# A change to a kernel

A Trainium2 kernel in raw Bass. Each change is traced through the code before it is run; then its result is given, and at the end why.

## The inputs

From the reference program:

~~~python
D_MODEL = 1024
BATCH = 1
SEQ = 256
DEPTH = 1
N_HEADS_ATTN = 8
HEAD_DIM = 64
ROPE_DIM = HEAD_DIM // 4
ROPE_THETA = 500000.0
N_HEADS_IDX = 8
IDX_DIM = 64
TOPK_MAX = 256
Q_BLOCK = 128
N_POOL_GROUPS = 4
POOL_GROUP_DIM = 64
POOL_WINDOWS = (2, 4, 8, 16)
N_MEM = 256
N_HEADS_MEM = 4
N_BRANCHES = 3
N_EXPERTS = 32
TOP_K = 4
D_EXPERT = D_MODEL
SWIGLU_ALPHA = 1.702
SWIGLU_LIMIT = 7.0
MOE_BLOCK = 128
EPS = 1e-6
ATTN_W = N_HEADS_ATTN * HEAD_DIM
POOL_W = N_POOL_GROUPS * POOL_GROUP_DIM
MEM_W = N_HEADS_MEM * HEAD_DIM
IDXQ_W = N_HEADS_IDX * IDX_DIM
IN_SPLITS = (ATTN_W, ATTN_W, ATTN_W, IDXQ_W, IDX_DIM, N_HEADS_IDX, POOL_W, MEM_W)
IN_W = sum(IN_SPLITS)
kernel_name = "hybrid_dsa_pool_memory_moe_block"
_drawn_inputs = setup_inputs
def setup_inputs(seed: int = 0) -> dict:
    key = jax.random.key(seed)
    ks = jax.random.split(key, 24)
    f32 = jnp.float32
    L = DEPTH
    def nrm(k, shape, fan_in):
        return jax.random.normal(k, shape, f32) * (fan_in ** -0.5)
    def gain(k, shape):
        return 1.0 + 0.05 * jax.random.normal(k, shape, f32)
    def bias(k, shape, s=0.02):
        return s * jax.random.normal(k, shape, f32)
    return {
        "x": jax.random.normal(ks[0], (BATCH, SEQ, D_MODEL), f32),
        "mem": jax.random.normal(ks[1], (BATCH, N_MEM, D_MODEL), f32),
        "norm_mix_g": gain(ks[2], (L, D_MODEL)),
        "w_in": nrm(ks[3], (L, D_MODEL, IN_W), D_MODEL),
        "w_gate": nrm(ks[4], (L, D_MODEL, N_BRANCHES * D_MODEL), D_MODEL),
        "b_gate": bias(ks[5], (L, N_BRANCHES * D_MODEL)),
        "w_proj_attn": nrm(ks[6], (L, ATTN_W, D_MODEL), ATTN_W),
        "w_proj_pool": nrm(ks[7], (L, POOL_W, D_MODEL), POOL_W),
        "w_proj_mem": nrm(ks[8], (L, MEM_W, D_MODEL), MEM_W),
        "pool_w_group": nrm(ks[9], (L, N_POOL_GROUPS, POOL_GROUP_DIM, POOL_GROUP_DIM), POOL_GROUP_DIM),
        "pool_scale": gain(ks[10], (L, POOL_W)),
        "mem_norm_g": gain(ks[11], (L, D_MODEL)),
        "w_mem_kv": nrm(ks[12], (L, D_MODEL, 2 * MEM_W), D_MODEL),
        "w_out": nrm(ks[13], (L, D_MODEL, D_MODEL), D_MODEL),
        "norm_ffn_g": gain(ks[14], (L, D_MODEL)),
        "w_router": nrm(ks[15], (L, D_MODEL, N_EXPERTS), D_MODEL),
        "b_router": bias(ks[16], (L, N_EXPERTS), 0.01),
        "w_up": nrm(ks[17], (L, N_EXPERTS, D_MODEL, 2 * D_EXPERT), D_MODEL),
        "b_up": bias(ks[18], (L, N_EXPERTS, 2 * D_EXPERT)),
        "w_down": nrm(ks[19], (L, N_EXPERTS, D_EXPERT, D_MODEL), D_EXPERT),
        "b_down": bias(ks[20], (L, N_EXPERTS, D_MODEL)),
        "norm_final_g": gain(ks[21], (D_MODEL,)),
    }
def setup_inputs(seed=0):
    import zlib
    import numpy as np
    out = dict(_drawn_inputs(seed))
    spreads = {}
    factors = {'b_gate': 3.714, 'mem_norm_g': 3.436, 'b_up': 5.587, 'b_down': 6.378}
    for name, (base, spread) in spreads.items():
        noise = np.random.default_rng([zlib.crc32(name.encode()), seed]).standard_normal(out[name].shape)
        drawn = base * np.exp(spread * noise) if base else spread * noise
        out[name] = __import__('jax').numpy.asarray(drawn.astype(out[name].dtype))
    for name, factor in factors.items():
        out[name] = (out[name] * factor).astype(out[name].dtype)
    return out
~~~

## The kernel

This version passes the check below. Parts that the changes do not touch are left out, as marked.

~~~python
from contextlib import ExitStack
import concourse.bass as bass
from concourse import mybir
F32 = mybir.dt.float32
BF16 = mybir.dt.bfloat16
F32R = mybir.dt.float32r
I32 = mybir.dt.int32
ALU = mybir.AluOpType
ACT = mybir.ActivationFunctionType
AX = mybir.AxisListType
P = 128
S = 256
B = S // P
D = 1024
KC = D // P
# ... lines 16 to 18 left out
MHEADS = 4
MPAIRS = MHEADS // 2
PAIRS = (MHEADS + HEADS) // 2
HD = 64
# ... lines 23 to 26 left out
NE = 32
# ... lines 28 to 32 left out
SLOTS = 64
MAX_ROUNDS = S // SLOTS
BIG = 3.0e38
TAKEN = -3.4e38
UNSEL = -1.0e30
C_Q, C_K, C_V, C_IQ, C_IK, C_IW, C_U, C_QM = 0, 512, 1024, 1536, 2048, 2112, 2120, 2376
# ... lines 39 to 44 stand in the diff
FRONT = ["A", "IQ", "Q", "K", "V", "QM", "KV", "G0", "G1", "G2", "G3", "G4", "G5", "PA", "PPM", "O0", "O1"]
UP_W = 2 * FE
UP_CHUNKS = D // P
DOWN_W = 2 * D
DOWN_SLOTS = FE // P // 2
# ... lines 50 to 75 left out
def psum_jobs():
    jobs = [("gains", "dve")]
# ... lines 78 to 84 left out
    jobs += [(("idx", h), "act") for h in range(IHEADS)]
    jobs += [("pool", "dve")]
    jobs += [(("V", b), "act") for b in range(B)] + [("mix", "dve")]
    jobs += [("qmT", "act"), ("kmT", "act"), ("vm", "act")]
    jobs += [(("qT", j), "act") for j in range(2)] + [(("kT", j), "act") for j in range(2)]
    jobs += [(("sc", n), "act") for n in range(2)]
    for m in range(PAIRS):
        jobs += [(("gate", 4 * m + i), "act") for i in range(2)]
        jobs += [(("pT", 2 * m + i), "act") for i in range(2)]
        if m + 1 < PAIRS:
            jobs += [(("sc", 2 * m + 2 + i), "act" if m + 1 < MPAIRS else "dve") for i in range(2)]
            jobs += [(("gate", 4 * m + 2 + i), "act") for i in range(2)] + [(("o", m), "dve")]
        else:
            jobs += [(("gate", 4 * m + 2), "act"), (("o", m), "dve"), (("gate", 4 * m + 3), "act")]
    for f in range(KC):
        jobs += [(("br", f, i), "mix") for i in range(3)]
# ... lines 101 to 107 stand in the diff
FILLED = {name: n + 1 for n, (name, _) in enumerate(JOBS)}
BANK = {name: n % 8 for n, (name, _) in enumerate(JOBS)}
OWNER = dict(JOBS)
EMPTIED = {}
for _o in ("act", "dve"):
    for _n, _name in enumerate([j for j, o in JOBS if o == _o]):
        EMPTIED[_name] = _n + 1
for _f in range(KC):
    for _n in range(3):
        EMPTIED["br", _f, _n] = _f + 1
LAST_USE = {"KV": FILLED["vm"]}
LAST_SPLIT = {name: n + 1 for n, (name, _, _) in enumerate(UNITS)}
def unit_read(u):
    name, kind, j = UNITS[u]
    if name in ("O0", "O1"):
        hf = int(name[1])
# ... lines 124 to 133 left out
def hybrid_layer_kernel(nc, x, mem, w_in, w_gate, w_proj_attn, w_proj_pool, w_proj_mem, gains, pool_w_group,
# ... lines 135 to 137 left out
    with ctx:
        def sb(name, shape, dt=F32):
            return ctx.enter_context(nc.sbuf_tensor(name, shape, dt))
        def sem(name):
            return ctx.enter_context(nc.semaphore(name))
# ... lines 143 to 148 left out
        h_s = sb("h_s", [P, B, D])
# ... lines 150 to 152 left out
        def at(name, shape, offset, dt=F32):
            return nc.alloc_sbuf_tensor_at(name, shape, dt, offset=offset)
        gm_at = nc.sbuf_base + (-nc.sbuf_base) % 32
        gm_area = sb("gm_area", [P, 3 * KC * S + B * D])
        gate_area = at("gate_area", [P, 3 * KC, S], gm_at)
# ... lines 158 to 170 left out
        my_area = sb("my_area", [P, KC * M + 6 * S + 2 * (P + S)])
# ... lines 172 to 176 left out
        misc = sb("misc", [P, 1536])
        pT_at = nc.sbuf_base + (-nc.sbuf_base) % 32
        pl_area = sb("pl_area", [P, 2 * S + PIECE_W])
        pT_s = at("pT_s", [P, 2, 2 * S], pT_at)
        ib_area = at("ib_area", [P, S + 2 * (P + S)], pT_at + 4096)
        wg_s = at("wg_s", [P, G // 2, HD], pT_at + 8192)
        causal = at("causal", [P, P], pT_at + 8704)
# ... lines 184 to 196 stand in the diff
        st = sb("st", [P, 32])
        eps_s = sb("eps_s", [P, 1])
        warm = sb("warm", [P, 1])
# ... lines 200 to 206 stand in the diff
        posm = sb("posm", [P, B, NE + 1])
        rounds_i = sb("rounds_i", [1, 1], I32)
        def view(area, start, *dims):
            n = 1
            for d in dims:
                n *= d
            flat = area[:].rearrange("p a b -> p (a b)") if len(area.shape) == 3 else area[:]
            flat = flat[:, start:start + n]
            if len(dims) == 2:
                return flat.rearrange("p (a b) -> p a b", a=dims[0])
            if len(dims) == 3:
                return flat.rearrange("p (a b c) -> p a b c", a=dims[0], b=dims[1])
            return flat
        iq_s = view(gate_area, 0, B, 512)
        q_s = view(gate_area, 1024, B, 512)
# ... lines 222 to 228 left out
        xn2 = xn_area
# ... lines 230 to 247 left out
        relu_s = lg_s
        mix_t = view(memT, 0, 2, S)
        x2T = memT
        b_rows = view(mem_s, 0, 512 + 256)
        b_split = [view(mem_s, 768 + 384 * i, 384).bitcast(BF16) for i in range(3)]
# ... lines 253 to 258 stand in the diff
        act_s = lin
        xeT = view(gate_area, 2048, KC // 2, P)
        actT = view(gate_area, 2560, KC // 2, P)
        sel_slot = view(gate_area, 3072, B, SLOTS)
        put = view(gate_area, 3200, B, P)
        putT = view(gate_area, 3456, B, P)
        hot = view(gate_area, 3712, SLOTS // 2).bitcast(BF16)
# ... lines 266 to 270 left out
        unused = xe_s.bitcast(BF16)
# ... lines 272 to 281 left out
        got_router = sem("got_router")
# ... lines 283 to 286 left out
        bank_filled = sem("bank_filled")
        act_emptied = sem("act_emptied")
        dve_emptied = sem("dve_emptied")
# ... lines 290 to 301 left out
        scaled = sem("scaled")
        roped = sem("roped")
        relu_used = sem("relu_used")
        max_ready = sem("max_ready")
        exp_ready = sem("exp_ready")
        p_ready = sem("p_ready")
# ... lines 308 to 313 stand in the diff
        weighted = sem("weighted")
        last_squares = sem("last_squares")
        g_final = sem("g_final")
        route_done = sem("route_done")
        dve_own = sem("dve_own")
# ... lines 319 to 345 left out
        def unit_views(u):
            name, kind, j = UNITS[u]
            cols = {"A": A_W, "QM": 256, "P": D}.get(name, 512)
# ... lines 349 to 366 left out
        def _(sp):
            for b in range(B):
                sp.dma_start(h_s[:, b, :], x[0, b * P:(b + 1) * P, :]).then_inc(got_x[b], 16)
# ... lines 370 to 378 left out
            for n, name in enumerate(FRONT):
                if n >= RING_SLOTS:
                    before_it = FRONT[n - RING_SLOTS]
                    if before_it in LAST_SPLIT:
                        sp.wait_ge(lo_ready, LAST_SPLIT[before_it])
                    else:
                        sp.wait_ge(bank_filled, LAST_USE[before_it])
                for ap, at in src[name]:
                    k, cols = ap.shape[1], ap.shape[2]
                    s = (n % RING_SLOTS) * RS + at
                    dst = ring[:, s:s + k * cols].rearrange("p (k n) -> p k n", n=cols)
                    sp.dma_start(dst, ap).then_inc(got_block[n % RING_SLOTS], 16)
                if name == "A":
# ... lines 392 to 398 stand in the diff
                              (br_s[:, 0, :], b_router.to_broadcast([P, NE])), (br_s[:, 1, :], b_router.to_broadcast([P, NE]))]
                    for dst, s in consts:
                        sp.dma_start(dst, s).then_inc(got_const, 16)
            def load(e, n, slot):
# ... lines 403 to 406 left out
                sp.dma_start(wslot[slot], src_w).then_inc(got_piece[slot], 16)
# ... lines 408 to 412 left out
            sp.wait_ge(bias_split, 1)
            for i in range(3):
                for q in range(4):
                    rows_of, row = slice(NE * q, NE * (q + 1)), slice(NE * i, NE * (i + 1))
                    sp.dma_start(b_part[row, 512 * q:512 * q + 512], b_split[i][rows_of, 0:512]).then_inc(got_parts, 16)
                    sp.dma_start(b_part[row, UP_W + 256 * q:UP_W + 256 * q + 256], b_split[i][rows_of, 512:768])\
                      .then_inc(got_parts, 16)
            sp.wait_ge(bank_filled, FILLED["o", PAIRS - 1])
            load(1, 0, 6)
            sp.wait_ge(act_emptied, EMPTIED["gate", 3 * KC - 1])
            load(1, 2, 8)
            load(1, 4, 10)
            sp.wait_ge(lo_ready, LAST_SPLIT["P"])
            load_over("PA")
            load_over("PPM")
            sp.wait_ge(got_parts, 24 * 16)
            sp.wait_ge(merged_lo_ready, KC)
            load(1, 1, 7)
            for name in ("O0", "O1"):
                sp.wait_ge(lo_ready, LAST_SPLIT[name])
                load_over(name)
# ... lines 434 to 440 stand in the diff
                for m in range(first, GROUP * PIECES):
                    sp.wait_ge(piece_used, n_group * (GROUP * PIECES) + PIECE_BEFORE[m] + 1)
                    load(e0 + m // PIECES, m % PIECES, SLOT_OF[m])
            load_group((0, 0), WSLOTS)
            with sp.Fori(1, NE // GROUP) as g:
                load_group((g * GROUP, g), 0)
            sp.wait_ge(route_done, 1)
            rounds = rounds_of(sp)
            with sp.If(rounds > 1):
                with sp.Fori(1, rounds) as r:
                    with sp.Fori(0, NE // GROUP) as g:
                        load_group((g * GROUP, r * (NE // GROUP) + g), 0)
            sp.wait_ge(glu_done, NE * rounds)
            sp.dma_start(gf_bc, norm_final_g.to_broadcast([P, D])).then_inc(got_late, 16)
            for n in range(2 * B):
                b, cols = n // 2, slice(n % 2 * 512, n % 2 * 512 + 512)
                sp.wait_ge(g_final, n + 1)
                sp.dma_start(out[0, b * P:(b + 1) * P, cols], fin[:, b, cols]).then_inc(stored, 16)
            sp.wait_ge(stored, 16 * 2 * B)
        @block.gpsimd
        def _(pool):
            nc.gpsimd.memset(ones[:], 1.0).then_inc(ones_set, 1)
# ... lines 463 to 467 left out
        def _(act):
            own = [0]
            def link(ins):
                own[0] += 1
                ins.then_inc(act_own, 1)
                act.wait_ge(act_own, own[0])
            act.dma_start(ident[:], ident_c).then_inc(got_ident, 16)
            act.dma_start(graw[0:gains.shape[0], :], gains).then_inc(got_gains, 16)
            def squares_of(src, at, b, unused=None):
                return nc.scalar.activation(view(gate_area, 2048 + 1024 * b, D) if unused is None else unused, src[:, b, :],
                                            ACT.Square, accum_out=st[:, at + b:at + b + 1])
# ... lines 479 to 481 left out
            def split(u):
                if u >= UNIT_SLOTS:
                    which, value = unit_read(u - UNIT_SLOTS)
                    act.wait_ge({"unit_used": unit_used, "bank_filled": bank_filled}[which], value)
# ... lines 486 to 491 left out
                nc.scalar.activation(hi, src, ACT.Copy).then_inc(hi_ready, 1)
# ... lines 493 to 499 left out
            def empty(name):
                act.wait_ge(bank_filled, FILLED[name])
                return bank(name)
            act.wait_ge(dve_emptied, EMPTIED["gains"])
# ... lines 504 to 520 left out
            def copy(name, dst, part=None):
                t = empty(name)
                src_ap = t if part is None else part(t)
                nc.scalar.activation(dst, src_ap, ACT.Copy).then_inc(act_emptied, 1)
# ... lines 525 to 539 left out
            for h in range(IHEADS):
# ... lines 541 to 543 left out
                nc.scalar.activation(relu_s[:, h % 2, :], t[:, 0:P + S], ACT.Relu, scale=HD ** -0.5)\
                  .then_inc(act_emptied, 1)
            split(19)
            nc.scalar.activation(warm[:], eps_s[:], ACT.Exp)
            act.wait_ge(bank_filled, FILLED["memT", 3])
# ... lines 549 to 559 left out
            act.dma_start(wr_s, rows(w_router[0])).then_inc(got_router, 16)
            copy("qmT", qmT, pair)
            act.wait_ge(bank_filled, FILLED["vm"])
# ... lines 563 to 569 left out
            def gate(m):
                t = empty(("gate", m))
                nc.scalar.activation(gates[:, m, :], t[:, 0:S], ACT.Tanh, bias=gate_b[:, m:m + 1], scale=0.5)\
                  .then_inc(act_emptied, 1)
# ... lines 574 to 576 left out
            def exps(n):
                act.wait_ge(max_ready, n + 1)
                if n >= 2:
                    act.wait_ge(bank_filled, FILLED["pT", n - 2])
                for b in range(B):
# ... lines 582 to 585 left out
                    ins = nc.scalar.activation(p_s[:, n % 2, b * S:b * S + w], src_ap, ACT.Exp,
                                               bias=sm[:, n % 2, b:b + 1], scale=HD ** -0.5,
                                               accum_out=sm[:, n % 2, 2 + b:3 + b])
                    if n < MHEADS and b == B - 1:
                        ins.then_inc(act_emptied, 1)
                        act.wait_ge(act_emptied, EMPTIED["sc", n])
# ... lines 592 to 594 left out
            def copy_pT(n):
                t = empty(("pT", n))
                if n >= 2:
                    act.wait_ge(bank_filled, FILLED["o", n // 2 - 1])
                if n < MHEADS:
                    nc.scalar.activation(pT_s[:, n % 2, :], t, ACT.Copy).then_inc(act_emptied, 1)
                else:
                    nc.scalar.activation(pT_s[:, n % 2, 0:S + P], t[:, 0:S + P], ACT.Copy).then_inc(act_emptied, 1)
            act.wait_ge(dve_emptied, EMPTIED["mix"])
# ... lines 604 to 618 left out
            act.wait_ge(bank_filled, FILLED["o", PAIRS - 1])
            act.dma_start(g2_bc, norm_ffn_g.to_broadcast([P, D])).then_inc(got_late, 16)
            for f in range(KC):
                split(P_UNIT + UNIT_SLOTS + f)
                act.wait_ge(merged_ready, f + 1)
                nc.scalar.activation(merged_hi[:, f, :], bank(("br", f, 0))[:, 0:S], ACT.Copy)\
                  .then_inc(merged_hi_ready, 1)
            for u in range(O_UNIT + UNIT_SLOTS, len(UNITS)):
                split(u)
            def copy_x2T(b, hf):
                t = empty(("x2T", b, hf))
                nc.scalar.activation(x2T[:, 4 * hf:4 * hf + 4, b * P:(b + 1) * P],
# ... lines 631 to 644 stand in the diff
            ins.then_inc(route_exp, 1)
            def copy_gathered(i):
                act.wait_ge(gathered, i + 1)
                nc.scalar.activation(xe_s, psum[:, XE_BANK, :], ACT.Copy).then_inc(xe_copied, 1)
            def copy_xeT(i):
                act.wait_ge(xe_turned, i + 1)
                nc.scalar.activation(xeT, psum[:, XET_BANK, :].rearrange("p (q c) -> p q c", c=P), ACT.Copy)\
# ... lines 652 to 656 left out
            with act.Fori(0, rounds) as r:
                with act.Fori(0, NE // GROUP) as g:
                    for u in range(GROUP):
# ... lines 660 to 665 left out
                        nc.scalar.activation(putT, psum[:, PUT_BANK, 0:B * P].rearrange("p (b c) -> p b c", b=B),
                                             ACT.Copy).then_inc(putT_ready, 1)
# ... lines 668 to 672 left out
                        nc.scalar.activation(y_s, psum[:, DOWN_BANK, :], ACT.Copy).then_inc(y_ready, 1)
            nc.scalar.activation(warm[:], eps_s[:], ACT.Sqrt)
            for b in range(B):
                act.wait_ge(added, 4 * NE * rounds + 2 * (b + 1))
                squares_of(h_s, 24, b).then_inc(last_squares, 1)
# ... lines 678 to 681 left out
        def _(dve):
            own = [0]
            def link(ins):
                own[0] += 1
                ins.then_inc(dve_own, 1)
                dve.wait_ge(dve_own, own[0])
            nc.vector.memset(eps_s[:], EPS).then_inc(got_eps, 1)
            def inverse_rms(at, count):
                dve.wait_ge(squares, count)
                nc.vector.reciprocal(st[:, at + 6:at + 8], st[:, at + 4:at + 6]).then_inc(inverse, 1)
                dve.wait_ge(inverse, count)
            def scale_rows(dst, src, at, count):
                inverse_rms(at, count)
                for b in range(B):
                    nc.vector.tensor_scalar(dst[:, b, :], src[:, b, :], st[:, at + 6 + b:at + 7 + b], None, ALU.mult)\
                      .then_inc(scaled, 1)
            def empty(name):
                dve.wait_ge(bank_filled, FILLED[name])
                return bank(name)
            t = empty("gains")
            nc.vector.tensor_copy(gT[:, 0:gains.shape[0]], t[:, 0:gains.shape[0]]).then_inc(dve_emptied, 1)
            scale_rows(xn_area, h_s, 0, 1)
            for j in range(4):
# ... lines 705 to 711 left out
                ins.then_inc(dve_emptied, 1)
            scale_rows(mem_s, mem_s, 8, 2)
            for b in range(B):
# ... lines 715 to 720 left out
                nc.vector.tensor_scalar(iw_s[:, b, :], t[:, o:o + IHEADS], IHEADS ** -0.5, None, ALU.mult)\
                  .then_inc(dve_emptied, 1)
                dve.wait_ge(dve_emptied, EMPTIED["A", b])
            rotated = [0]
            def rotate(t, b, heads):
# ... lines 726 to 733 left out
                nc.vector.tensor_tensor(v[:, :, 0:ROPE], c, s, ALU.add).then_inc(roped, 1)
# ... lines 735 to 739 left out
            for b in range(B):
                dve.wait_ge(act_emptied, EMPTIED["IQ", b])
                rotate(iq_s, b, HEADS)
            for j in range(4):
# ... lines 744 to 748 left out
                ins.then_inc(dve_emptied, 1)
            for b in range(B):
                dve.wait_ge(act_emptied, EMPTIED["Q", b])
                rotate(q_s, b, HEADS)
            for h in range(IHEADS):
                dve.wait_ge(act_emptied, EMPTIED["idx", h])
                for b in range(B):
                    cols = slice(b * P, P + b * S)
# ... lines 757 to 768 left out
            def take_top(b, first, n):
                cols = slice(b * P, P + b * S)
# ... lines 771 to 780 left out
            nc.vector.tensor_copy(pooledT, t.rearrange("p (g s) -> p g s", g=2)).then_inc(dve_emptied, 1)
            for b in range(B):
                dve.wait_ge(act_emptied, EMPTIED["K", b])
# ... lines 784 to 786 left out
            t = empty("mix")
            for c in range(2):
                ins = nc.vector.tensor_scalar(y_pool[:, c, :], t[:, c * S:(c + 1) * S],
                                              gT[:, 2 * KC + c:2 * KC + c + 1], None, ALU.mult)
            ins.then_inc(dve_emptied, 1)
            def bias_parts():
                dve.wait_ge(got_bias, 8 * 16)
                link(nc.vector.tensor_copy(b_split[0], b_rows))
                link(nc.vector.tensor_tensor(b_rows, b_rows, b_split[0], ALU.subtract))
# ... lines 796 to 802 stand in the diff
                    if n >= 2:
                        dve.wait_ge(p_ready, n - 1)
                    link(nc.vector.reduce_max(sm[:, n % 2, 4:6], t.rearrange("p (b s) -> p b s", b=B), AX.X))
                else:
                    t = empty(("sc", n))
                    dve.wait_ge(exp_ready, n - 1)
                    for b in range(B):
                        cols = slice(b * P, P + b * S)
                        ins = nc.vector.tensor_tensor(lg_s[:, n % 2, cols], t[:, cols], bias[:, cols], ALU.add)
                    ins.then_inc(dve_emptied, 1)
                    dve.wait_ge(dve_emptied, EMPTIED["sc", n])
                    for b in range(B):
                        cols = slice(b * P, P + b * S)
                        ins = nc.vector.reduce_max(sm[:, n % 2, 4 + b:5 + b], lg_s[:, n % 2, cols], AX.X)
                    link(ins)
# ... lines 818 to 827 left out
            def take_o(m):
                t = empty(("o", m))
                name, c = ("mem", m) if m < MPAIRS else ("attn", m - MPAIRS)
                hi, lo = (y[:, c, :] for y in y_parts[name])
                link(nc.vector.tensor_copy(hi, t[:, 0:S]))
                nc.vector.tensor_tensor(lo, t[:, 0:S], hi.bitcast(F32), ALU.subtract).then_inc(dve_emptied, 1)
# ... lines 834 to 838 left out
            for m in range(PAIRS):
                if m + 1 < PAIRS:
                    for n in (2 * m + 2, 2 * m + 3):
                        maxima(n)
                    for n in (2 * m + 2, 2 * m + 3):
# ... lines 844 to 849 stand in the diff
            dve.wait_ge(act_emptied, EMPTIED["gate", 3 * KC - 1])
            def take_merged_lo(f):
                dve.wait_ge(merged_hi_ready, f + 1)
                nc.vector.tensor_tensor(merged_lo[f], bank(("br", f, 0))[:, 0:S], merged_hi[:, f, :].bitcast(F32),
                                        ALU.subtract).then_inc(merged_lo_ready, 1)
            for f in range(KC):
                t = []
                for i in range(3):
                    t.append(empty(("br", f, i))[:, 0:S])
                    ins = nc.vector.scalar_tensor_tensor(out=mix_t[:, 0, :] if i == 1 else t[i],
                                                         in0=gates[:, KC * i + f, :], scalar=1.0, in1=t[i], op0=ALU.add,
                                                         op1=ALU.mult)
                    if i == 1:
                        link(ins)
                        nc.vector.tensor_tensor(mix_t[:, 1, :], t[0], mix_t[:, 0, :], ALU.add)
                link(ins)
                nc.vector.tensor_tensor(t[0], t[2], mix_t[:, 1, :], ALU.add).then_inc(merged_ready, 1)
                if f > 0:
# ... lines 868 to 883 stand in the diff
                ins = nc.vector.scalar_tensor_tensor(out=rt[:, b, TOP:], in0=t[:, b * NE:(b + 1) * NE],
                                                     scalar=st[:, 22 + b:23 + b], in1=br_s[:, b, :], op0=ALU.mult,
                                                     op1=ALU.add)
            ins.then_inc(dve_emptied, 1)
            dve.wait_ge(dve_emptied, EMPTIED["logits"])
            for b in range(B):
                ins = nc.vector.max(out=rt8[:, b, :], in_=rt[:, b, :])
            link(ins)
            nc.vector.tensor_scalar(rsm[:, 0:B], rt8[:, :, TOP:TOP + 1].rearrange("p b o -> p (b o)"), -1.0, None, ALU.mult)\
              .then_inc(route_max, 1)
            for b in range(B):
                ins = nc.vector.match_replace(out=rt_m[:, b, :], in_to_replace=rt8[:, b, :], in_values=rt[:, b, :],
                                              imm_value=TAKEN)
            link(ins)
            nc.vector.tensor_scalar(sel[:], rt_m[:, :, TOP:], (TAKEN - BIG) / 2, None, ALU.is_lt).then_inc(selected, 1)
            dve.wait_ge(selected, 1)
            dve.wait_ge(route_exp, 1)
            for b in range(B):
                ins = nc.vector.scalar_tensor_tensor(out=gex[:, b, :], in0=gex[:, b, :], scalar=1.0, in1=sel[:, b, :],
                                                     op0=ALU.mult, op1=ALU.mult, accum_out=rsm[:, 2 + b:3 + b])
            link(ins)
            link(nc.vector.reciprocal(rsm[:, 4:6], rsm[:, 2:4]))
            for b in range(B):
                ins = nc.vector.tensor_scalar(gts[:, b, :], gex[:, b, :], rsm[:, 4 + b:5 + b], None, ALU.mult)
            ins.then_inc(weighted, 1)
            def gather_columns(e, n):
                if n is not None:
                    dve.wait_ge(gathered, n)
                for b in range(B):
                    ins = nc.vector.tensor_scalar(sel_slot[:, b, :], iota[:, 0:SLOTS], posm[:, b, bass.ds(e, 1)],
                                                  st[:, 22 + b:23 + b], ALU.is_equal, ALU.mult)
                ins.then_inc(slots_ready, 1)
            t = empty("pos")
            pos = t[:, 0:B * NE].rearrange("p (b e) -> p b e", b=B)
# ... lines 918 to 926 stand in the diff
            nc.vector.tensor_scalar(posm[:, :, NE:NE + 1], posm[:, :, 0:1], -float(SLOTS), None, ALU.add)
            link(nc.vector.tensor_scalar(rt8[:, 1, 0:MAX_ROUNDS], rt8[:, 0, 0:MAX_ROUNDS], rsm[:, 6:7], None,
                                         ALU.is_lt))
            link(nc.vector.reduce_sum(rsm[:, 7:8], rt8[:, 1, 0:MAX_ROUNDS], AX.X))
            nc.vector.tensor_copy(rounds_i[:, :], rsm[0:1, 7:8]).then_inc(route_done, 1)
            def take_back(n):
                for j in range(4):
                    b, hf = j // 2, j % 2
                    cols = slice(hf * 512, hf * 512 + 512)
                    dve.wait_ge(put_done, 4 * n + j + 1)
                    nc.vector.tensor_tensor(h_s[:, b, cols], psum[:, BACK_BANKS[j], :], h_s[:, b, cols],
                                            ALU.add).then_inc(added, 1)
# ... lines 939 to 944 left out
            with dve.Fori(0, rounds) as r:
                with dve.Fori(0, NE // GROUP) as g:
                    for u in range(GROUP):
# ... lines 948 to 965 left out
                        nc.vector.tensor_tensor(act_s, lin, sig, ALU.mult).then_inc(act_ready, 1)
                nc.vector.tensor_scalar(posm[:], posm[:], -float(SLOTS), None, ALU.add).then_inc(dve_own, 1)
                dve.wait_ge(dve_own, link_base + r + 1)
            take_back(NE * rounds)
            for b in range(B):
                dve.wait_ge(squares, 4 + b)
                nc.vector.reciprocal(st[:, 30 + b:31 + b], st[:, 28 + b:29 + b]).then_inc(inverse, 1)
# ... lines 973 to 975 left out
                for hf in range(2):
                    cols = slice(hf * 512, hf * 512 + 512)
                    nc.vector.scalar_tensor_tensor(out=fin[:, b, cols], in0=h_s[:, b, cols],
                                                   scalar=st[:, 30 + b:31 + b], in1=gf_bc[:, cols], op0=ALU.mult,
                                                   op1=ALU.mult).then_inc(g_final, 1)
        @block.tensor
        def _(pe):
            def fill(name):
                n = FILLED[name] - 1
                if n >= 8:
                    prev, who = JOBS[n - 8]
                    pe.wait_ge(emptied[who], EMPTIED[prev])
                return bank(name)
            def done(ins):
                ins.then_inc(bank_filled, 1)
            def keep_busy(t, count):
                for _ in range(count):
                    nc.tensor.matmul(t[:, 3 * P:4 * P], ones[:], ones[:], start=True, stop=True)
# ... lines 994 to 1023 left out
            def project(name, cols):
                t = [fill((name, b)) for b in range(B)]
                for j in range(KC // 2):
                    if name == "A":
                        pe.wait_ge(dve_emptied, EMPTIED["xT", j])
# ... lines 1029 to 1056 left out
            pe.wait_ge(act_emptied, EMPTIED["ikT"])
# ... lines 1058 to 1077 left out
            pe.wait_ge(dve_emptied, EMPTIED["pool"])
            for g in range(G):
                part = slice(HD * (g % 2), HD * (g % 2 + 1))
# ... lines 1081 to 1089 left out
            def chunk_T(t, last_of_job):
# ... lines 1091 to 1094 left out
                ins.then_inc(bank_filled if last_of_job else unit_used, 1)
# ... lines 1096 to 1099 left out
            pe.wait_ge(dve_emptied, EMPTIED["memT", 3])
# ... lines 1101 to 1139 left out
            def attend(m):
                t = fill(("o", m))
                pe.wait_ge(act_emptied, EMPTIED["pT", 2 * m + 1])
                for s in range(2):
                    for i in range(2):
                        part = slice(HD * i, HD * (i + 1))
                        n = 2 * m + i
                        if m < MPAIRS:
                            v, cols = vm_s[:, s, n * HD:(n + 1) * HD], slice(0, S)
                        else:
                            v, cols = v_s[:, s, (n - MHEADS) * HD:(n - MHEADS + 1) * HD], slice(s * P, S)
# ... lines 1151 to 1155 left out
            pe.wait_ge(act_emptied, EMPTIED["vm"])
            scores(0)
            for m in range(PAIRS):
# ... lines 1159 to 1162 left out
                if m + 1 == MPAIRS:
                    pe.wait_ge(act_emptied, EMPTIED["kT", 1])
# ... lines 1165 to 1172 left out
            pe.wait_ge(dve_emptied, EMPTIED["o", PAIRS - 1])
            for f in range(KC):
                hi, lo = next_unit()
                k0 = 0
                for i, name in enumerate(("attn", "pool", "mem")):
# ... lines 1178 to 1184 left out
                    done(ins)
            def out_unit(t, hf, j):
                hi, lo = next_unit()
                for b in range(B):
                    for i in range(2):
                        k = 2 * j + i
                        if hf == 0 and b == 0:
                            pe.wait_ge(merged_lo_ready, k + 1)
                        s = slice(b * P, (b + 1) * P)
                        ins = three_passes(t[b], (merged_hi[:, k, s], merged_lo[k][:, s]), (hi[:, i, :], lo[:, i, :]),
                                           k == 0, k == KC - 1)
                    if j == KC // 2 - 1:
                        done(ins)
                if j < KC // 2 - 1:
# ... lines 1199 to 1214 stand in the diff
                out_unit(t, 0, j)
            t = [fill(("out", b, 1)) for b in range(B)]
            out_unit(t, 1, 0)
            out_unit(t, 1, 1)
            turn_h(0, 0)
# ... lines 1220 to 1244 stand in the diff
                    for hf in range(2):
                        ins = nc.tensor.matmul(psum[hf * SLOTS:(hf + 1) * SLOTS, XE_BANK, :], sel_slot[:, b, :],
                                               xn2[:, b, hf * 512:hf * 512 + 512], start=(b == 0), stop=(b == B - 1))
                ins.then_inc(gathered, 1)
            def turn_gathered(n):
                pe.wait_ge(xe_copied, n + 1)
                for q in range(KC // 2):
                    ins = nc.tensor.transpose(psum[:, XET_BANK, q * P:(q + 1) * P], xe_s[:, q * P:(q + 1) * P], ident[:])
                ins.then_inc(xe_turned, 1)
            def put_back(n):
                pe.wait_ge(y_ready, n + 1)
                pe.wait_ge(putT_ready, n + 1)
                for j in range(4):
                    b, hf = j // 2, j % 2
                    part = slice(hf * SLOTS, (hf + 1) * SLOTS)
                    nc.tensor.matmul(psum[:, BACK_BANKS[j], :], putT[part, b, :], y_s[part, :],
                                     start=True, stop=True).then_inc(put_done, 1)
            def bank_free(n):
                last = [name for name, _ in JOBS if BANK[name] == n][-1]
                pe.wait_ge(emptied[OWNER[last]], EMPTIED[last])
# ... lines 1265 to 1269 left out
            pe.wait_ge(dve_emptied, EMPTIED["total"])
            pe.wait_ge(act_emptied, EMPTIED["x2T", 1, 1])
            pe.wait_ge(parts_ready, 1)
# ... lines 1273 to 1282 left out
            with pe.Fori(0, rounds) as r:
                with pe.Fori(0, NE // GROUP) as g:
                    n_group = r * (NE // GROUP) + g
                    for u in range(GROUP):
# ... lines 1287 to 1324 left out
                        for j in range(DOWN_SLOTS):
                            w = piece(u, UP_PIECES + j // 2, n_group)[:, j % 2 * DOWN_W:(j % 2 + 1) * DOWN_W]
                            for t_ in range(2):
                                for c in range(2):
                                    at = t_ * D + 512 * c
                                    f = 2 * j + t_
                                    lhsT = actT[:, f % 4, (f // 4) * SLOTS:(f // 4 + 1) * SLOTS]
                                    ins = nc.tensor.matmul(psum[c * SLOTS:(c + 1) * SLOTS, DOWN_BANK, :], lhsT,
# ... lines 1333 to 1335 left out
                            if j == 0:
                                for c in range(2):
                                    at = UP_W + 512 * c
                                    nc.tensor.matmul(psum[c * SLOTS:(c + 1) * SLOTS, DOWN_BANK, :], hot[0:96, :],
                                                     b_part[0:96, at:at + 512], start=False, stop=False)
            put_back(NE * rounds)
# ... lines 1342 to 1348 stand in the diff
    ang = np.arange(S, dtype=f)[:, None] * inv[None, :]
    cos, sin = np.cos(ang).astype(f), np.sin(ang).astype(f)
    rope = np.concatenate([cos, cos, -sin, sin], axis=1)
    t = np.arange(S)
    pool = np.zeros((S, G, S), f)
    for g, w in enumerate((2, 4, 8, 16)):
# ... lines 1355 to 1361 stand in the diff
        "w_out", "norm_ffn_g", "w_router", "b_router", "w_up", "b_up", "w_down", "b_down", "norm_final_g",
        "c_ident", "c_iota", "c_before", "c_causal", "c_rope", "c_pool", "c_expert"]
def kernel(**inputs):
    import numpy as np
    import concourse.bacc as bacc
    from concourse.bass_utils import run_bass_kernel_spmd
# ... lines 1368 to 1374 stand in the diff
    down = data["w_down"].reshape(NE, DOWN_PIECES, 4, P, D)
    data["w_down"] = np.ascontiguousarray(down.transpose(0, 1, 3, 2, 4)).reshape(NE, DOWN_PIECES, P, PIECE_W)
    for k, v in shape_constants().items():
        data["c_" + k] = v
    arrays, args = {}, []
    for name in _INS:
        a = data[name]
        arrays[f"in_{name}"] = a
        args.append(nc.dram_tensor(f"in_{name}", a.shape, mybir.dt.from_np(a.dtype), kind="ExternalInput").ap())
# ... lines 1384 to 1387 left out
~~~

## The check

Each version is built for the chip and then run in the instruction-level simulator with its race detector on. The run must end, and the outputs must be finite and agree with the reference within bounds. A version can fail by a data race, a semaphore race, a deadlock, NaN or inf, wrong values, a read of memory that it has not written, or a refusal by the build. The simulator fills memory that was never written with NaN and refuses most reads of bytes that still belong to an earlier tile.

## Change 1, to the kernel above

~~~diff
--- before.py
+++ after.py
@@ -39,6 +39,7 @@
 IN_W = 2632
 A_W = C_QM - C_IK
 GB = 2 * KC + 2
+G2 = GB + 3 * KC
 N_CONST = 9
 RING_SLOTS = 4
 RS = 4096
@@ -101,7 +102,8 @@
     jobs += [(("out", 0, 0), "dve"), (("out", 1, 0), "dve")]
     jobs += [(("x2T", 0, 0), "act"), (("x2T", 1, 0), "act")]
     jobs += [(("out", 0, 1), "dve"), (("out", 1, 1), "dve")]
-    jobs += [(("x2T", 0, 1), "act"), (("x2T", 1, 1), "act"), ("logits", "dve")]
+    jobs += [(("x2T", 0, 1), "act"), (("x2T", 1, 1), "act")]
+    jobs += [(("part", b), "act") for b in range(B)] + [("logits", "dve")]
     jobs += [("pos", "dve"), ("total", "dve")]
     return jobs
 JOBS = psum_jobs()
@@ -184,13 +186,15 @@
         rope = at("rope", [P, B, 2 * ROPE], pT_at + 9216)
         gT = at("gT", [P, 64], pT_at + 9472)
         gate_b = at("gate_b", [P, 3 * KC], pT_at + 9728)
-        expert_f = at("expert_f", [96, NE], pT_at + 9856)
+        before_f = at("before_f", [P, P], pT_at + 10112)
         top8 = at("top8", [P, 2, 8], pT_at + 9984)
         sm = at("sm", [P, 2, 8], pT_at + 10048)
         br_s = sb("br_s", [P, B, NE])
         ident = sb("ident", [P, P])
         iota = sb("iota", [P, P])
-        before = sb("before", [P, P])
+        before = sb("before", [P, P], BF16)
+        ones_b = sb("ones_b", [P, P], BF16)
+        fold = sb("fold", [P, NE])
         ones = sb("ones", [P, P])
         rope_t = sb("rope_t", [P, 2, 8, ROPE])
         expert_b = sb("expert_b", [96, NE], BF16)
@@ -200,7 +204,7 @@
         rt = sb("rt", [P, B, 36])
         rt_m = sb("rt_m", [P, B, 36])
         rt8 = sb("rt8", [P, B, 8])
-        sel = sb("sel", [P, B, NE])
+        sel = sb("sel", [P, B, NE], BF16)
         gex = sb("gex", [P, B, NE])
         gts = sb("gts", [P, B, NE])
         rsm = sb("rsm", [P, 8])
@@ -253,6 +257,7 @@
         b_part = misc[:, :].bitcast(BF16)
         wr_s = rope_t[:, :, :, :].rearrange("p a h r -> p (a h r)").rearrange("p (k e) -> p k e", e=NE)
         g2_bc = view(yl_area, 4 * S, D)
+        parts_T = view(gate_area, 0, B, P)
         glu = view(gate_area, 0, FE // 2)
         lin = view(gate_area, 512, FE // 2)
         sig = view(gate_area, 1024, FE // 2)
@@ -308,6 +313,9 @@
         merged_ready = sem("merged_ready")
         parts_ready = sem("parts_ready")
         got_parts = sem("got_parts")
+        router_scaled = sem("router_scaled")
+        first_squares = sem("first_squares")
+        sums_ready = sem("sums_ready")
         route_max = sem("route_max")
         route_exp = sem("route_exp")
         selected = sem("selected")
@@ -392,7 +400,7 @@
                     sp.dma_start(rope[:], rope_c.rearrange("(b p) c -> p b c", p=P)).then_inc(got_rope, 16)
                     sp.dma_start(mem_s[:], mem.rearrange("a (b p) d -> p (a b) d", p=P)).then_inc(got_mem, 16)
                 if name == "K":
-                    consts = [(iota[:], iota_c), (before[:], before_c), (causal[:], causal_c), (expert_f[:], expert_c),
+                    consts = [(iota[:], iota_c), (before_f[:], before_c), (causal[:], causal_c), (fold[:], expert_c),
                               (pool_a, pool_c.rearrange("(b p) g t -> p b g t", p=P)),
                               (wg_s[0:HD], pool_w_group[0].rearrange("(j h) c d -> h c j d", h=2)[0]),
                               (wg_s[HD:P], pool_w_group[0].rearrange("(j h) c d -> h c j d", h=2)[1]),
@@ -434,7 +442,8 @@
             sp.wait_ge(bank_filled, FILLED["out", B - 1, 1])
             for q in range(4, 6):
                 load(0, q, q)
-            sp.wait_ge(bank_filled, FILLED["logits"])
+            sp.wait_ge(bank_filled, FILLED["part", B - 1])
+            sp.wait_ge(scaled, 4 * B)
             load(1, 3, 9)
             def load_group(g, first):
                 e0, n_group = g
@@ -631,14 +640,18 @@
                                      t.rearrange("p (k s) -> p k s", k=4), ACT.Copy).then_inc(act_emptied, 1)
             copy_x2T(0, 0)
             copy_x2T(1, 0)
+            for b in range(B):
+                act.wait_ge(dve_emptied, EMPTIED["out", b, 0])
+                nc.scalar.activation(unused[:, 0:512], h_s[:, b, 0:512], ACT.Square,
+                                     accum_out=st[:, 16 + b:17 + b]).then_inc(first_squares, 1)
+                act.wait_ge(first_squares, b + 1)
             nc.scalar.activation(warm[:], eps_s[:], ACT.Sqrt)
-            act.wait_ge(dve_emptied, EMPTIED["out", 0, 1])
-            link(squares_of(h_s, 16, 0, unused))
             copy_x2T(0, 1)
-            act.wait_ge(dve_emptied, EMPTIED["out", 1, 1])
-            link(squares_of(h_s, 16, 1, unused))
+            copy_x2T(1, 1)
+            for b in range(B):
+                nc.scalar.activation(parts_T[:, b, :], empty(("part", b))[:, 0:P], ACT.Copy).then_inc(act_emptied, 1)
+            act.wait_ge(sums_ready, 1)
             root(16)
-            copy_x2T(1, 1)
             act.wait_ge(route_max, 1)
             for b in range(B):
                 ins = nc.scalar.activation(gex[:, b, :], rt[:, b, TOP:], ACT.Exp, bias=rsm[:, b:b + 1])
@@ -796,7 +809,9 @@
                 link(nc.vector.tensor_copy(b_split[1], b_rows))
                 link(nc.vector.tensor_tensor(b_rows, b_rows, b_split[1], ALU.subtract))
                 nc.vector.tensor_copy(b_split[2], b_rows).then_inc(bias_split, 1)
-                nc.vector.tensor_copy(expert_b[:], expert_f[:]).then_inc(parts_ready, 1)
+                nc.vector.tensor_copy(before[:], before_f[:])
+                nc.vector.memset(ones_b[:], 1.0)
+                nc.vector.tensor_copy(expert_b[:], fold[0:96, :]).then_inc(parts_ready, 1)
             def maxima(n):
                 if n < MHEADS:
                     t = empty(("sc", n))
@@ -844,6 +859,9 @@
                         normalise(n)
                 take_o(m)
                 if m == 3:
+                    dve.wait_ge(got_router, 16)
+                    gain = gT[:, G2:G2 + KC].rearrange("p (k o) -> p k o", o=1).to_broadcast([P, KC, NE])
+                    nc.vector.tensor_tensor(wr_s, wr_s, gain, ALU.mult).then_inc(router_scaled, 1)
                     hi, lo = y_parts["pool"]
                     link(nc.vector.tensor_copy(hi, y_pool))
                     link(nc.vector.tensor_tensor(lo, y_pool, hi.bitcast(F32), ALU.subtract))
@@ -868,16 +886,29 @@
                     take_merged_lo(f - 1)
             take_merged_lo(KC - 1)
             dve.wait_ge(got_late, 16)
-            for hf in range(2):
-                for b in range(B):
-                    t = empty(("out", b, hf))
-                    cols = slice(hf * 512, hf * 512 + 512)
-                    nc.vector.scalar_tensor_tensor(out=h_s[:, b, cols], in0=t, scalar=0.5, in1=h_s[:, b, cols],
-                                                   op0=ALU.mult, op1=ALU.add).then_inc(dve_emptied, 1)
-                    dve.wait_ge(dve_emptied, EMPTIED["out", b, hf])
-                    nc.vector.tensor_tensor(xn2[:, b, cols], h_s[:, b, cols], g2_bc[:, cols], ALU.mult)\
-                      .then_inc(scaled, 1)
+            def residual(b, hf):
+                t = empty(("out", b, hf))
+                cols = slice(hf * 512, hf * 512 + 512)
+                nc.vector.scalar_tensor_tensor(out=h_s[:, b, cols], in0=t, scalar=0.5, in1=h_s[:, b, cols],
+                                               op0=ALU.mult, op1=ALU.add).then_inc(dve_emptied, 1)
+                dve.wait_ge(dve_emptied, EMPTIED["out", b, hf])
+            def scale_half(b, hf):
+                cols = slice(hf * 512, hf * 512 + 512)
+                nc.vector.tensor_tensor(xn2[:, b, cols], h_s[:, b, cols], g2_bc[:, cols], ALU.mult).then_inc(scaled, 1)
+            for b in range(B):
+                residual(b, 0)
+                scale_half(b, 0)
             nc.vector.memset(rt[:, :, 0:TOP], BIG)
+            for b in range(B):
+                residual(b, 1)
+                ins = nc.vector.scalar_tensor_tensor(out=unused[:, 512:1024], in0=h_s[:, b, 512:1024], scalar=1.0,
+                                                     in1=h_s[:, b, 512:1024], op0=ALU.mult, op1=ALU.mult,
+                                                     accum_out=st[:, 18 + b:19 + b])
+                link(ins)
+            dve.wait_ge(first_squares, B)
+            nc.vector.tensor_tensor(st[:, 16:18], st[:, 16:18], st[:, 18:20], ALU.add).then_inc(sums_ready, 1)
+            for b in range(B):
+                scale_half(b, 1)
             inverse_rms(16, 3)
             t = empty("logits")
             for b in range(B):
@@ -918,9 +949,9 @@
             nc.vector.scalar_tensor_tensor(out=posm[:, :, 0:NE], in0=pos, scalar=1.0, in1=sel[:], op0=ALU.add,
                                            op1=ALU.mult).then_inc(dve_emptied, 1)
             dve.wait_ge(dve_emptied, EMPTIED["pos"])
-            link(nc.vector.tensor_scalar(posm[:, :, 0:NE], posm[:, :, 0:NE], -1.0, None, ALU.add))
             gather_columns(0, None)
-            nc.vector.tensor_scalar(rt8[:, 0, 0:MAX_ROUNDS], iota[:, 0:MAX_ROUNDS], float(SLOTS), None, ALU.mult)
+            nc.vector.tensor_scalar(rt8[:, 0, 0:MAX_ROUNDS], iota[:, 0:MAX_ROUNDS], float(SLOTS), -float(SLOTS),
+                                    ALU.mult, ALU.add)
             t = empty("total")
             nc.vector.reduce_max(rsm[:, 6:7], t[:, 0:NE], AX.X).then_inc(dve_emptied, 1)
             dve.wait_ge(dve_emptied, EMPTIED["total"])
@@ -1199,16 +1230,16 @@
                     ins.then_inc(unit_used, 1)
             def turn_h(b, hf):
                 t = fill(("x2T", b, hf))
-                pe.wait_ge(scaled, 2 * B + 2 * hf + b + 1)
+                pe.wait_ge(dve_emptied, EMPTIED["out", b, hf])
                 for c in range(4):
                     k = 4 * hf + c
-                    ins = nc.tensor.transpose(t[:, c * P:(c + 1) * P], xn2[:, b, k * P:(k + 1) * P], ident[:])
+                    ins = nc.tensor.transpose(t[:, c * P:(c + 1) * P], h_s[:, b, k * P:(k + 1) * P], ident[:])
                 done(ins)
-            def logits(b, hf):
+            def logit_parts(b, hf):
                 pe.wait_ge(act_emptied, EMPTIED["x2T", b, hf])
-                for k in range(4 * hf, 4 * hf + 4):
-                    ins = nc.tensor.matmul(t_logits[:, b * NE:(b + 1) * NE], x2T[:, k, b * P:(b + 1) * P], wr_s[:, k, :],
-                                           start=(b == 0 and k == 0), stop=(b == B - 1 and k == KC - 1))
+                for q in range(4):
+                    ins = nc.tensor.matmul(t_part[b][NE * q:NE * (q + 1), 0:P], wr_s[:, 4 * hf + q, :],
+                                           x2T[:, 4 * hf + q, b * P:(b + 1) * P], start=(hf == 0), stop=(hf == 1))
                 return ins
             t = [fill(("out", b, 0)) for b in range(B)]
             for j in range(KC // 2):
@@ -1220,25 +1251,29 @@
             turn_h(1, 0)
             out_unit(t, 1, 2)
             out_unit(t, 1, 3)
-            t_logits = fill("logits")
-            pe.wait_ge(got_router, 16)
-            logits(0, 0)
-            logits(1, 0)
             turn_h(0, 1)
+            t_part = [fill(("part", b)) for b in range(B)]
+            pe.wait_ge(router_scaled, 1)
+            logit_parts(0, 0)
+            logit_parts(1, 0)
             turn_h(1, 1)
+            for b in range(B):
+                done(logit_parts(b, 1))
+            t = fill("logits")
+            for b in range(B):
+                pe.wait_ge(act_emptied, EMPTIED["part", b])
+                ins = nc.tensor.matmul(t[:, b * NE:(b + 1) * NE], parts_T[:, b, :], fold[:], start=True, stop=True)
+            done(ins)
             t_total = fill("total")
-            keep_busy(t_total, 3)
-            logits(0, 1)
-            done(logits(1, 1))
             t = fill("pos")
-            keep_busy(t_total, 7)
+            keep_busy(t_total, 5)
             pe.wait_ge(selected, 1)
             nc.tensor.matmul(t[:, 0:NE], before[:], sel[:, 0, :], start=True, stop=True)
-            nc.tensor.matmul(t[:, NE:2 * NE], ones[:], sel[:, 0, :], start=True, stop=False)
+            nc.tensor.matmul(t[:, NE:2 * NE], ones_b[:], sel[:, 0, :], start=True, stop=False)
             done(nc.tensor.matmul(t[:, NE:2 * NE], before[:], sel[:, 1, :], start=False, stop=True))
             t = t_total
-            nc.tensor.matmul(t[:, 0:NE], ones[:], sel[:, 0, :], start=True, stop=False)
-            done(nc.tensor.matmul(t[:, 0:NE], ones[:], sel[:, 1, :], start=False, stop=True))
+            nc.tensor.matmul(t[:, 0:NE], ones_b[:], sel[:, 0, :], start=True, stop=False)
+            done(nc.tensor.matmul(t[:, 0:NE], ones_b[:], sel[:, 1, :], start=False, stop=True))
             def gather(n):
                 pe.wait_ge(slots_ready, n + 1)
                 for b in range(B):
@@ -1342,7 +1377,7 @@
 def shape_constants():
     import numpy as np
     f = np.float32
-    iota = np.tile(np.arange(SLOTS, dtype=f), (P, P // SLOTS))
+    iota = np.tile(np.arange(1, SLOTS + 1, dtype=f), (P, P // SLOTS))
     before = np.triu(np.ones((P, P), f), 1)
     causal = np.where(np.arange(P)[None, :] <= np.arange(P)[:, None], f(0), f(-BIG)).astype(f)
     inv = np.power(f(500000.0), -np.arange(HALF, dtype=f) / f(HALF)).astype(f)
@@ -1355,7 +1390,7 @@
         lo = np.maximum(t + 1 - w, 0)
         inside = (t[:, None] >= lo[None, :]) & (t[:, None] <= t[None, :])
         pool[:, g, :] = inside / (t + 1 - lo)[None, :] - (t[:, None] == t[None, :])
-    expert = np.tile(np.eye(NE, dtype=f), (3, 1))
+    expert = np.tile(np.eye(NE, dtype=f), (P // NE, 1))
     return {"ident": np.eye(P, dtype=f), "iota": iota, "before": before, "causal": causal, "rope": rope,
             "pool": pool, "expert": expert}
 _INS = ["x", "mem", "w_in", "w_gate", "w_proj_attn", "w_proj_pool", "w_proj_mem", "gains", "pool_w_group", "w_mem_kv",
@@ -1368,7 +1403,8 @@
     nc = bacc.Bacc("TRN2", target_bir_lowering=False, num_devices=1, dynamic_dma_scratch_size=1024)
     data = {k: np.ascontiguousarray(v) for k, v in inputs.items()}
     data["gains"] = np.concatenate([data[k].reshape(-1, P) for k in
-                                    ("norm_mix_g", "mem_norm_g", "pool_scale", "b_gate")])
+                                    ("norm_mix_g", "mem_norm_g", "pool_scale", "b_gate",
+                                     "norm_ffn_g")])
     data["norm_final_g"] = data["norm_final_g"].reshape(1, D)
     up = data["w_up"].reshape(NE, UP_PIECES, 2, P, UP_W)
     data["w_up"] = np.ascontiguousarray(up.transpose(0, 1, 3, 2, 4)).reshape(NE, UP_PIECES, P, PIECE_W)
~~~

### Trace

1. The hunks, in order.
- `G2 = GB + 3 * KC` = 18 + 24 = 42, a gT column.
- Jobs: `("part", 0)` and `("part", 1)`, owned by act, go before logits.
- Buffers: `expert_f` goes, `before_f` comes at pT_at+10112; `before` and `sel` become BF16; `ones_b` and `fold` are new.
- `parts_T` is a view of gate_area floats 0 to 255.
- Semaphores: `router_scaled`, `first_squares`, `sums_ready`.
- SP: constants go to `before_f` and `fold`; the slot 9 load has new waits.
- ACT: half-row squares, part copies, and root(16) after `sums_ready`.
- DVE: casts, wr_s times the gain, a split residual, posm without the -1, rounds thresholds.
- PE: transposes h_s, makes four-quadrant parts, a fold matmul, and bf16 counting matmuls.
- Host: iota from 1, expert tiled 4 times, gains with norm_ffn_g.

2. Gain columns. The gains rows are 8+8+2+24+8 = 50. `gT[:, 0:gains.shape[0]]` copies 50 of 64 columns, so columns 42 to 49 exist and hold norm_ffn_g[k*128+p]. The declaration of `graw` is left out. The broadcast is [P,8,1] to [P,8,32] and wr_s is [P,8,32], as rope_t has 2*8*16 = 256 floats. `dve.wait_ge(got_router, 16)` covers the DMA; ACT issues that DMA before qmT, so the wait at m == 3 can be met.

3. Could a weight load overwrite gT or `before_f` first? Layout: gate_b 9728 to 9824, top8 9984 to 10048, sm 10048 to 10112, before_f 10112 to 10624; pl_area is 2048 + 4*PIECE_W bytes, and PIECE_W = 4*D = 4096 by the host reshape, so it holds it. Of the printed placements none reaches 10112; some views are left out. Which slot covers this area is not printed. A load that waits for gate 23 follows o(5) on PE, which needs exponentials that need maxima(11), issued by DVE at m = 4, after the scaling at m = 3. VectorE is a strict FIFO by the Trainium skill's PSUM page, and the maxima are linked, so that order covers the gT read. The cast of before_f stands where expert_f was read.

4. Fill order against job numbers. From base n: out00, out10, x2T00, x2T10, out01, out11, x2T01, x2T11, part0, part1, logits, pos, total. PE's completions: out pair, turn_h(0,0), turn_h(1,0), out_unit(1,3) twice, turn_h(0,1), turn_h(1,1), part0, part1, logits, pos, total. They agree. part0 and part1 take the banks of out00 and out10 (dve waits), logits that of x2T00, pos that of x2T10, total that of out01. All were emptied by instructions that need nothing later.

5. DVE empties out00, out10, out01, out11, logits, pos, total, which is the EMPTIED order. ACT empties x2T00, x2T10, x2T01, x2T11, part0, part1, also in order. Does PE's later `pe.wait_ge(act_emptied, EMPTIED["x2T", 1, 1])` miss the part banks, now the last act jobs? PE already waited for `EMPTIED["part", b]` for both b before the logits matmuls, so no.

6. Deadlock round the new semaphores. ACT's first squares need out00 and out10 emptied by DVE. DVE then does residual(0,1) and residual(1,1), which need PE's out_unit(1,3). PE reaches it after turn_h(0,0) and turn_h(1,0), which need DVE's first halves and bank space. DVE waits `first_squares` >= 2, already behind ACT's copies of x2T00 and x2T10. ACT waits `sums_ready` only after the part copies; PE's parts need x2T01 and x2T11, copied earlier on ACT. DVE's inverse_rms(16, 3) waits for root. No cycle.

7. st columns. ACT writes 16, 17; DVE writes 18, 19 with links, waits for first_squares, and adds into 16:18 with sums_ready. root then gives 20:22 and the reciprocal 22:24. The columns 0 to 15 and 24 to 31 are untouched. Only the root body is left out.

8. Scratch `unused`: ACT uses columns 0:512, DVE 512:1024, so the two never meet. The placement of xe_s is left out; ACT's first write now follows out00 rather than out01. If it lies in gate_area with its neighbours, DVE's last read of gates comes before out00 on DVE, so the write is ordered after that read. Later writes by copy_gathered follow the gather, which follows DVE.

9. parts_T: ACT writes floats 0 to 255 after part is filled, long after gates[:,0,:] was read at f = 0. PE reads it after `act_emptied`; glu reuses the bytes only in the expert loop, behind logits.

10. Logit parts. For q = 0..3 the output is partitions 32q to 32q+31, columns 0:128: lhsT [128,32], moving [128,128]. The Trainium skill's TensorE page gives output starts 0/32/64/96 as column tiles. `start` at hf 0 clears the bank in its own quadrant only, so the four groups stay separate, and hf 1 accumulates. Fold: out[token,e] = sum over q of part[32q+e, token], since expert is the 32-identity tiled 4 times. Gain moved into the weights gives the same product up to fp32 rounding. The two logits matmuls each start and stop; the second clears bits, not data.

11. fold is written by DMA as [128,32] and the constant has 128 rows. DVE reads it in bias_parts behind the constants wait in the same place as before; PE comes after DVE's later semaphores. `ones_b` and `before` are written by DVE before parts_ready, and PE reads them after `selected`. Both operands of the counting matmuls are bf16 zeros and ones, summed in fp32, so they are exact. `ones` stays F32 for keep_busy.

12. h_s transposes: `pe.wait_ge(dve_emptied, EMPTIED["out", b, hf])` matches the residual that writes those columns. xn2 is now read first by gather, which waits for slots_ready, issued by DVE after all scale halves.

13. Slot numbering. posm = (pos+1)*sel; position 0 gives 1 and matches iota's first column; unselected gives 0 and matches none of 1..64. After one round 65 becomes 1 and unselected -64. Thresholds: iota 1,2,3,4 times 64 minus 64 = 0, 64, 128, 192, as before. The construction of `put` is left out; with the same posm and iota it shifts alike.

14. Slot 9: `scaled` counts 2 + 2 from scale_rows and 4 halves, so 4*B = 8 is its final value. Part1 filled covers every x2T read, scaled 8 every g2_bc read and DVE's use of `unused`.

15. Space: before frees 256 bytes, ones_b takes 256, fold takes 128, sel frees 128. Net zero.

16. The riskiest access is ACT's earlier write to `unused`; if xe_s is in gate_area, the wait on out00 orders it after DVE's last read of gates. Nothing printed leads to a failure, so a pass is the forecast.

Verdict before the run: it passes the check (chance of passing: 83 in 100).

### Result

The version passed the check.

## Why change 1 passed

A near version failed with a data race:

~~~text
RaceCondition: Single-core race (core 0)
WRITE(my_area) without proper synchronization with prior op READ(yl_area_63) which is DVE instruction #288, but this WRITE is only synchronized with DVE instructions through #284. The current op is SDMA packets on HWDGE queue of SP (qSPDynamicHW) engines 0,1,2,3,4,5,6,7,8,9,10,11,12,13,14,15 (#65 on engine 0).
Prior Instruction I-2398 : DVE TensorTensor out=[dt.float32@xn_area_set+1536:[[2048, 128], [1, 512]]] in=[dt.float32@h_s_set+1536:[[2048, 128], [1, 512]], dt.float32@yl_area_63_set+1536:[[2304, 128], [1, 512]]] op=AluOpType.mult  update:S[scaled]++1
[cut]
~~~

From that version to this one:

~~~diff
--- before.py
+++ after.py
@@ -443,5 +443,6 @@
             for q in range(4, 6):
                 load(0, q, q)
-            sp.wait_ge(bank_filled, FILLED["logits"])
+            sp.wait_ge(bank_filled, FILLED["part", B - 1])
+            sp.wait_ge(scaled, 4 * B)
             load(1, 3, 9)
             def load_group(g, first):
~~~

The fragile place is the early load `load(1, 3, 9)`. The message shows a DMA write to `my_area` meeting DVE instruction #288, `I-2398`. That instruction reads `yl_area_63`, where `g2_bc` is a view, and its output at `xn_area_set+1536` is `scale_half(1, 1)`.

Before the change, `turn_h` waited on `scaled` and transposed `xn2`, so a filled logits bank implied that all scaling was done. Now `turn_h` waits only for `EMPTIED["out", b, hf]` and reads `h_s`, while the second-half scaling runs after the sums. The near version still waited only for `FILLED["logits"]`. That orders DVE as far as the residuals, and the message says through #284.

The passing version adds `sp.wait_ge(scaled, 4 * B)`. The count is 2 + 2 from the two `scale_rows` calls and 4 from `scale_half`, so 8 is reached only by the last `g2_bc` read. `FILLED["part", B - 1]` covers the `x2T` reads.

The deciding rule is in the code and the message: a wait on PE's bank no longer orders DVE's scaling. That slot 9 reaches `g2_bc` is likely, from the message; its placement is left out.

On a chip. No chip run of this version is shown, and a pass in the simulator leaves that open.

The trace in hindsight. The forecast was right. Step 14 decided it: `scaled` ends at 8 and covers every `g2_bc` read, which is what the near version lacked. Step 16 named ACT's write to `unused` as the riskiest access; the near run shows the slot 9 load was a place that really broke. Steps 3, 7, 8 and 13 rested on left-out lines: the slot and view placements, the `root` body, the place of `xe_s` and the building of `put`. The pass settles those doubts for the simulator.

To carry over. When a consumer is moved from a scaled buffer to its unscaled source, check every wait that relied on that consumer to prove the scaling finished, above all a load that overwrites the scale's own operand.
